# A change to a kernel

A Trainium2 kernel in raw Bass. Each change is traced through the code before it is run; then its result is given, and at the end why.

## The inputs

From the reference program:

~~~python
D_MODEL = 1024
BATCH = 1
SEQ = 512
DEPTH = 1
GRID_W = 64
CTX_LEN = 256
D_A = D_MODEL
HEAD_A = 64
H_A = D_A // HEAD_A
R_W = 64
R_A = 64
R_G = 128
SHIFT_W = 3
GN_EPS = 64e-5
D_B = D_MODEL
CHUNK = 128
G_B = 8
C_B = D_B // G_B
N_EXP = 16
CAP_FACTOR = 2
D_FF = 2 * D_MODEL
N_RWKV = 3 * D_A + 2 * R_W + 2 * R_A + R_G
N_IN = N_RWKV + 2 * D_B + 2 * D_MODEL
ALPHA = (2 * DEPTH) ** 0.25
BETA = (8 * DEPTH) ** -0.25
LN_EPS = 1e-5
_first_inputs = first_inputs
_narrow_inputs = first_inputs
DEPTH_2 = 2
N_EVEN = (DEPTH_2 + 1) // 2
N_ODD = DEPTH_2 // 2
EPS = 1e-6
DA_HEADS = 4
DA_HEAD_DIM = 64
DA_WIDTH = DA_HEADS * 2 * DA_HEAD_DIM
Q_BLOCK = 128
T5_BUCKETS = 32
T5_MAX_DIST = 128
LRU_WIDTH = D_MODEL // 2
LRU_BLOCKS = 8
LRU_BLOCK = LRU_WIDTH // LRU_BLOCKS
CONV_W = 4
CONV_PAD = (2, 1)
LRU_C = 8.0
EVEN_IN = 4 * DA_WIDTH + 2 * LRU_WIDTH
EVEN_MIX = DA_WIDTH + LRU_WIDTH
NA_HEADS = 16
NA_HEAD_DIM = 64
NA_WIDTH = NA_HEADS * NA_HEAD_DIM
NA_WIN_R = 8
NA_WIN_C = 16
def setup_inputs(seed=0):
    out = dict(first_inputs(seed))
    for name, value in second_inputs(seed + 1).items():
        if name != "x":
            out[name + "_2"] = value
    return out
def setup_inputs(seed=0):
    import zlib
    import numpy as np
    out = dict(_drawn_inputs(seed))
    spreads = {}
    factors = {'ada_b_2': 6.959,
     'norm_g_2': 8.0,
     'final_g_2': 8.519,
     't5_table_2': 8.0,
     'da_lam_2': 8.0,
     'da_subln_g_2': 8.0,
     'lru_conv_b_2': 8.0,
     'lru_w_a_2': 3.358,
     'lru_b_a_2': 47.69,
     'lru_b_x_2': 8.0,
     'na_rpb_2': 8.0}
    for name, (base, spread) in spreads.items():
        noise = np.random.default_rng([zlib.crc32(name.encode()), seed]).standard_normal(out[name].shape)
        drawn = base * np.exp(spread * noise) if base else spread * noise
        out[name] = __import__('jax').numpy.asarray(drawn.astype(out[name].dtype))
    for name, factor in factors.items():
        out[name] = (out[name] * factor).astype(out[name].dtype)
    return out
~~~

## The kernel

This version passes the check below. Parts that the changes do not touch are left out, as marked.

~~~python
from contextlib import ExitStack
import concourse.bass as bass
import numpy as np
from concourse import mybir
F32 = mybir.dt.float32
ALU = mybir.AluOpType
ACT = mybir.ActivationFunctionType
AX = mybir.AxisListType
P = 128
T, TC, D = 512, 256, 1024
TA = T + TC
KT = D // P
NX, NC_ = T // P, TC // P
# ... lines 14 to 34 left out
        self.bank = [stack.enter_context(nc.psum_tensor(f"bank{i}", [P, 512], F32)) for i in range(8)]
# ... lines 36 to 52 left out
def start_at_one(sp, sems):
    for sem in sems.values():
        sp.sem_inc(sem, 1)
class Conditioning:
    W = 512
    def __init__(self, k, s, name, chunks, ring, row_banks, mod_bank):
# ... lines 59 to 62 left out
        self.w_in = [k.sem(f"{name}_w{i}") for i in range(len(ring))]
        self.used, self.row_moved, self.turned, self.added = (k.sem(f"{name}_{x}") for x in "used row_moved turned added".split())
    def load(self, sp, i):
# ... lines 66 to 68 left out
        sp.dma_start(self.ring[i % R].rearrange("p (j n) -> p j n", j=KT),
                     w.rearrange("(p j) n -> p j n", j=KT)[:, :, c:c + self.W]).then_inc(self.w_in[i % R], 16)
    def product(self, pe, i):
        k, R = self.k, len(self.ring)
        pe.wait_ge(self.w_in[i % R], 16 * (i // R + 1))
# ... lines 74 to 101 left out
def idle_products(pe, k, o, n):
    per = o.shape[1] // P
    for _ in range(n):
        pe.matmul(o.rearrange("p (a c) -> p a c", a=per), k.ident[:], k.ident[:].unsqueeze(1).to_broadcast([P, per, P]),
                  start=True, stop=True, skip_group_check=True)
class WeighedSums:
# ... lines 108 to 117 left out
        self.own = None
    def load(self, sp, i):
        w, c, _ = self.chunks[i]
# ... lines 121 to 125 left out
    def weigh(self, dve, i):
        own = self.own = self.own or Steps(dve, self.steps)
        _, _, which = self.chunks[i]
# ... lines 129 to 161 left out
def stage_modulated_norm(k, hT, w_low, low_loaded, masks, sc):
# ... lines 163 to 165 left out
    S = {n: k.sem("n1_" + n) for n in names}
    own_d, own_p = k.sem("n1_dve"), k.sem("n1_pool")
    with ExitStack() as s, nc.Block() as block:
# ... lines 169 to 194 left out
        def _(sp):
# ... lines 196 to 205 left out
            sp.dma_start(w_low, A["w_in"][0, :, 3 * D:N_RWKV].rearrange("(j p) n -> p j n", p=P)).then_inc(low_loaded, 16)
            copy_scan_masks(sp, masks)
        @block.gpsimd
        def _(pool):
# ... lines 210 to 223 left out
        def _(act):
# ... lines 225 to 253 left out
        def _(dve):
# ... lines 255 to 295 left out
        def _(pe):
            def turn(t):
                pe.wait_ge(S["normed"], t + 1)
                for half in range(2):
                    n = 2 * t + half
                    if n >= 4:
                        pe.wait_ge(S["evicted"], n - 3)
                    for j in range(4):
                        c = (4 * half + j) * P
                        last = pe.transpose(k.bank[TURN_BANK[n % 4]][:, j * P:j * P + P], xt[:, t, c:c + P], k.ident[:])
                    last.then_inc(S["turned"], 1)
# ... lines 307 to 310 left out
            turn(0)
            turn(1)
            cond.product(pe, 1)
            turn(2)
            turn(3)
# ... lines 316 to 320 left out
            turn(4)
            turn(5)
# ... lines 323 to 336 left out
STEPS = TA // HEAD
CTX_STEPS = TC // HEAD
LEVELS = 5
MASK_COPIES = 3
def scan_masks(k, s):
    return dict(
# ... lines 343 to 347 left out
        made=k.sem("masks_made"),
        copied=k.sem("masks_copied"),
    )
def make_scan_masks(pool, own, m):
# ... lines 352 to 361 left out
    def keep(view, base, pattern, mult, fill=0.0, op=ALU.is_ge):
        return own.then(pool.affine_select(out=view, in_=view, compare_op=op, fill=fill, base=base,
                                           pattern=pattern, channel_multiplier=mult))
# ... lines 365 to 379 left out
    pool.sem_inc(m["made"], 1)
def copy_scan_masks(sp, m):
    lower, upper = slice(0, HEAD), slice(HEAD, P)
    sp.wait_ge(m["made"], 1)
# ... lines 384 to 416 left out
def stage_scan(k, hT, w_low, low_loaded, th, da, sg, ya, spare, m, first_chunk, first_loaded, loose, h_scale):
    nc, A = k.nc, k.A
    bank = k.bank
# ... lines 420 to 423 left out
    S = {n: k.sem("scan_" + n) for n in names}
# ... lines 425 to 430 left out
    with ExitStack() as s:
# ... lines 432 to 476 left out
        w_rkv = A["w_in"][0, :, 0:3 * D].rearrange("(i p) (s n c) -> p i s n c", p=P, s=3, n=KT)
# ... lines 478 to 512 left out
        def _(pe):
# ... lines 514 to 586 left out
            def scores(j, n):
# ... lines 588 to 591 left out
                z = sc.take(pe, "score", j, n)[:].rearrange("p (n d l t) -> p n d l t", n=2, d=2, l=2)
# ... lines 593 to 597 left out
                sc.fill(last, "score", j, n)
# ... lines 599 to 633 left out
            def product(j, g, l, sj, before, n):
                inverse, values, keys = live(j), live(sj) and before is not None and before >= CTX_STEPS, n is not None and n < STEPS - 1 and live(sj)
                if inverse:
                    product_ready(j, g, l)
                if values:
                    values_ready(sj, before)
                for q in range(8):
# ... lines 641 to 644 left out
                    if values and q not in (5, 6):
# ... lines 646 to 701 left out
            def right_ready(j, n):
# ... lines 703 to 710 left out
                sc.settled(pe, "score", j, n // 2 * 2 if n < CTX_STEPS else n)
# ... lines 712 to 726 left out
            def right_side_beside_scores(j, n, tj, tn):
                if live(j):
                    right_ready(j, n)
                if live(tj):
                    if tn == CTX_STEPS:
                        scores_ready(tj, 1)
                    o = sc.take(pe, "score", tj, tn)
# ... lines 734 to 740 left out
                if live(tj):
                    sc.fill(scored, "score", tj, tn)
# ... lines 743 to 975 left out
        def _(sp):
# ... lines 977 to 1022 left out
            sp.dma_start(first_chunk[:], A["w_in"][0, :, MERGE_V:MERGE_V + 512].rearrange("(j p) n -> p j n", p=P)).then_inc(first_loaded, 16)
# ... lines 1024 to 1026 left out
        def _(act):
# ... lines 1028 to 1069 left out
            def part_moved(j, g):
                if not live(j):
                    return
                if g == 0:
                    sc.settled(act, "score", j, 0)
                    sc.settled(act, "score", j, 2)
                else:
                    for n in range(4 * g, 4 * g + 4):
                        sc.settled(act, "score", j, n)
# ... lines 1079 to 1247 left out
        def _(pool):
# ... lines 1249 to 1319 left out
        def _(dve):
# ... lines 1321 to 1399 left out
            def parts(j, n):
                if not live(j):
                    return
                z = sc.read(dve, "score", j, n)
# ... lines 1404 to 1414 left out
                sc.free(last, "score", j, n)
# ... lines 1416 to 1588 left out
def stage_merge(k, hT, ya, x1, retired, first_chunk, first_loaded, ring1, u, ys, gates, xn, aff, ring, w_in_ex, loose, lt, iota_i, iota):
    nc, A = k.nc, k.A
    bank = k.bank
    U0, V0, G0 = N_RWKV, MERGE_V, N_RWKV + 2 * D
    w_in = lambda c: A["w_in"][0, :, c:c + 512]
    chunks = [w_in(V0), w_in(V0 + 512), w_in(U0), w_in(U0 + 512)] + [w_in(G0 + 512 * i) for i in range(4)]
    for name in ("w_branch_a", "w_branch_b", "w_out"):
        chunks += [A[name][0, :, 512 * i:512 * i + 512] for i in range(2)]
    made_ahead = [t for t, _ in AHEAD]
# ... lines 1598 to 1622 left out
    names = """x_in sgu_in ln1_in w_turned w_moved made moved_act moved_dve v_normed stats std iota_made iota_done lt_made row_mm row_moved
        diag_made l_stats l_std r_stats r_std sc2_made rows_mm rows_moved router_in normed turned turn_moved logits shifted e_done""".split()
    S = {n: k.sem("mg_" + n) for n in names}
    w_loaded = [first_loaded, k.sem("mg_w1"), k.sem("mg_w2")]
    own_d = k.sem("mg_dve")
    with ExitStack() as s, nc.Block() as block:
# ... lines 1629 to 1649 left out
        sw = gates[:, 0:2, :].rearrange("p a (g q) -> p (a g) q", q=P)
        xt = gates[:, 0:2 * NX, :].rearrange("p (n a) t -> p n (a t)", n=NX)
        @block.gpsimd
        def _(pool):
# ... lines 1654 to 1660 left out
        def _(sp):
            for c, src in enumerate(chunks):
# ... lines 1663 to 1670 left out
                if c > 2:
                    sp.wait_ge(S["made"], made_of_chunk[before_in_slot[c]])
# ... lines 1673 to 1684 left out
            sp.wait_ge(S["made"], at["y", NX - 1] + 1)
            load_expert_chunk(sp, expert_chunks(A), ring, w_in_ex, 0, EX_EARLY)
            sp.wait_ge(S["made"], at["y", 2 * NX - 1] + 1)
# ... lines 1688 to 1691 left out
        def _(pe):
            mm = pe.matmul
            def turn(t):
                pe.wait_ge(S["normed"], t + 1)
                if t == 0:
                    pe.wait_ge(S["rows_moved"], 4)
                    pe.wait_ge(S["row_moved"], 2)
                else:
                    pe.wait_ge(S["turn_moved"], 2 * t)
                for half in range(2):
                    for j in range(4):
                        c = (4 * half + j) * P
                        last = pe.transpose(bank[TURN[half]][:, j * P:j * P + P], xn[:, t, c:c + P], k.ident[:])
                    last.then_inc(S["turned"], 1)
# ... lines 1706 to 1714 left out
            for i, (kind, n, c) in enumerate(outs):
# ... lines 1716 to 1721 left out
                if i < len(AHEAD):
                    pe.sem_inc(S["made"], 1)
# ... lines 1724 to 1770 left out
                last.then_inc(S["made"], 1)
                for q in conds_turned.get(i, ()):
                    cond.to_channels(pe, q)
                if kind == "y":
# ... lines 1775 to 1777 left out
                    if h == 1 and t >= 1:
                        turn(t - 1)
# ... lines 1780 to 1782 left out
            turn(NX - 1)
# ... lines 1784 to 1786 left out
        def _(act):
            for i, (kind, n, _) in enumerate(outs):
                if mover[i] != "act":
                    continue
                act.wait_ge(S["made"], i + 1)
# ... lines 1792 to 1795 left out
                else:
                    dst, fn = gates[:, n, :], ACT.Sigmoid
# ... lines 1798 to 1833 left out
        def _(dve):
# ... lines 1835 to 1843 left out
            def stats(x, tiles):
                for t in tiles:
# ... lines 1846 to 1848 left out
                for t in tiles:
                    dve.bn_aggr(mv[:, t, :], st[:, t]).then_inc(S["stats"], 1)
            def norm(x, tiles, n_std, done):
                dve.wait_ge(S["std"], n_std)
                own.last(dve.reciprocal(rs[:, tiles[0]:tiles[-1] + 1], rs[:, tiles[0]:tiles[-1] + 1]))
                for t in tiles:
                    own.then(dve.tensor_scalar(x[:, t, :], x[:, t, :], mv[:, t, 0:1], rs[:, t:t + 1], ALU.subtract, ALU.mult))
                own.settle()
                for t in tiles:
                    own.then(dve.tensor_tensor(x[:, t, :], x[:, t, :], gain[:, 0, :], ALU.mult))
                own.settle()
                for t in tiles:
# ... lines 1861 to 1893 left out
            for i, (kind, n, _) in enumerate(outs):
# ... lines 1895 to 1903 left out
                dve.wait_ge(S["made"], i + 1)
# ... lines 1905 to 1910 left out
                elif kind == "a":
                    dve.wait_ge(S["moved_act"], 32)
                    dve.wait_ge(S["moved_dve"], nth[at["mix", n]])
                    dve.tensor_tensor(u[:, n, :], gates[:, n, :], o, ALU.mult).then_inc(S["moved_dve"], 1)
                elif kind == "b":
                    own.last(dve.tensor_tensor(gates[:, KT + n, :], gates[:, KT + n, :], o, ALU.mult))
                    dve.tensor_tensor(u[:, n, :], u[:, n, :], gates[:, KT + n, :], ALU.add).then_inc(S["moved_dve"], 1)
# ... lines 1918 to 1939 left out
def norm_rows(dve, own, x, st, mv, rs, stats, std, n_std, center=True):
# ... lines 1941 to 1951 left out
EX_RING, EX_EARLY = 8, 5
# ... lines 1953 to 1958 left out
def load_expert_chunk(sp, chunks, ring, w_in, q, i):
    w, e, a = chunks[i]
    slot = (q * EX_CHUNKS + i) % EX_RING
    sp.dma_start(ring[slot], w[q, e, a]).then_inc(w_in[slot], 16)
def stage_experts(k, x1, xn, aff, lt, iota, ring, w_in, ev_w, ev_loaded, even_counters):
    nc, A, bank = k.nc, k.A, k.bank
    PAIRS, RING, CHUNKS, NF = N_EXP // 2, EX_RING, EX_CHUNKS, D_FF // 512
# ... lines 1966 to 1968 left out
    S = {n: k.sem("ex_" + n) for n in names}
    own_d = k.sem("ex_dve")
    chunks = expert_chunks(A)
    with ExitStack() as s, nc.Block() as block:
# ... lines 1973 to 2000 left out
        def _(sp):
            for q in range(PAIRS):
                for i in range(CHUNKS):
# ... lines 2004 to 2006 left out
                    if n >= RING:
                        sp.wait_ge(S["used"], n - RING + 1)
                        load_expert_chunk(sp, chunks, ring, w_in, q, i)
# ... lines 2010 to 2016 left out
        def _(pool):
# ... lines 2018 to 2020 left out
        def _(pe):
# ... lines 2022 to 2034 left out
            def both(q, i, outs, lhs, width, first, last):
                nth = q * CHUNKS + i
                for e in range(2):
                    pe.wait_ge(w_in[(nth + e) % RING], 16 * ((nth + e) // RING + 1))
# ... lines 2039 to 2084 left out
            for q in range(PAIRS):
# ... lines 2086 to 2112 left out
                more = q < PAIRS - 1
                if more:
                    gather(q + 1, 0)
                turn_hidden(q, 0)
                if more:
                    gather(q + 1, 1)
                    turn_places(q + 1)
                for f in range(NF):
                    if f < NF - 1:
                        if f == 0 and more:
                            pe.wait_ge(S["place_moved"], q + 2)
                        if f == 1 and more:
                            pe.wait_ge(S["gx_moved"], part_no(q + 1, 0))
                        if f == 2 and more:
# ... lines 2127 to 2145 left out
        def _(act):
# ... lines 2147 to 2195 left out
        def _(dve):
# ... lines 2197 to 2299 left out
DA_HEADS, LRU_C, LAM_INIT = 4, 8.0, 0.8 - 0.6
NEVER = -1e30
def t5_starts():
    n = np.arange(1, T).astype(np.float32)
    large = 8 + (np.log(n / np.float32(8)) / np.float32(np.log(16.0)) * np.float32(8)).astype(np.int32)
    b = np.where(n < 8, n.astype(np.int32), np.minimum(large, 15))
    return [0] + [int(n[np.argmax(b == i)]) for i in range(1, 16)] + [T]
EVEN_COUNTERS = """tab_in bias_stored bias_in lam_in prep small_in row_made zeroed
    bd_in proj xb_moved gb_moved ga_moved qkv_moved conv_done gate_mm gates_done a_done tanh_done root_in root_done u_done
    logits scored top_done e_done attn_done attn_turned attnT_moved pv square std o_done o_turned a_mixed b_mixed""".split()
ODD_COUNTERS = """rpb_in zeroed outer_made table_made table_stored mask_made mask_copied bias_masked proj qk_moved v_moved g_moved
    logits scored top_done e_done p_done turned pT_moved pv mixed""".split()
def stage_even_mixer(k, hT, mixT, w, w_loaded, retired, x, ahead, S):
    nc, A, bank = k.nc, k.A, k.bank
    ORDER = EV_ORDER
    own_d, own_p = k.sem("ev_dve"), k.sem("ev_pool")
    E = {n: k.sem("eo_" + n) for n in "w_in row_mm row_moved made gated added square root normed turned moved_a moved_d gain_made h_even h_odd".split()}
    own_e = k.sem("eo_dve")
# ... lines 2318 to 2324 stand in the diff
    w_in = even_columns(A)
    starts = t5_starts()
    with ExitStack() as s, nc.Block() as block:
        tab = k.sb("t5_tab", [DA_HEADS, 32], s)
        xn = k.sb("eo_xn", [P, NX, D], s)
        skew = xn[:].rearrange("p n d -> p (n d)")[:, 0:DA_HEADS * 7 * P].rearrange("p (h c) -> p h c", h=DA_HEADS)
        out_w = k.sb("eo_w", [P, 2, KT, 512], s)
        row = k.sb("eo_row", [P, 2, 512], s)
        gated = k.sb("eo_gated", [P, 2, 512], s)
        rows = gated[0:DA_HEADS].rearrange("p a n -> p (a n)")
        squares = k.sb("eo_ss", [P, NX], s)
        rms_eps = k.sb("eo_eps", [P, 1], s)
        rms_gain = k.sb("eo_gain", [P, KT], s)
        bias = k.sb("t5_bias", [P, DA_HEADS, 7 * P], s)
        lam4 = k.sb("lam4", [P, 4, HEAD], s)
        lam2 = k.sb("lam2", [P, 2], s)
# ... lines 2341 to 2370 left out
        def _(sp):
            def gates(j):
                sp.wait_ge(S["gate_mm"], 1 + j * 4)
                for g, name in enumerate(("lru_w_a_2", "lru_w_x_2")):
                    blocks = A[name][0].rearrange("r (n b) c d -> n b r c d", b=2)
                    for r in range(2):
                        for b in range(2):
                            e = slice(HEAD * b, HEAD * b + HEAD)
                            sp.dma_start(bd[e, 2 * g + r, e], blocks[j, b, r]).then_inc(S["bd_in"], 16)
# ... lines 2380 to 2384 left out
            sp.dma_start(skew, bass.AP(bias_rows, 0, [[1, P], [2 * T, DA_HEADS], [1, 7 * P]])).then_inc(S["bias_in"], 16)
            sp.wait_ge(S["zeroed"], 1 + 1)
            gates(0)
            for h in range(2):
                sp.dma_start(out_w[:, h], A["even_w_out_2"][0][:, 512 * h:512 * h + 512].rearrange("(j p) n -> p j n", p=P)).then_inc(E["w_in"], 16)
            for j in range(1, DA_HEADS):
                for turn, i in enumerate(ORDER):
                    sp.wait_ge(S["proj"], 1 + (j - 1) * 6 + turn + 1)
                    sp.dma_start(w[:, i], w_in[j, i]).then_inc(w_loaded[i], 16)
                gates(j)
            sp.wait_ge(S["proj"], 1 + DA_HEADS * 6)
# ... lines 2396 to 2398 left out
        def _(pool):
# ... lines 2400 to 2405 left out
            for b in range(16):
                lo, hi = starts[b], starts[b + 1] - 1
                own.then(pool.tensor_copy(rows[:, T - 1 + lo:T + hi], tab[:, b:b + 1].to_broadcast([DA_HEADS, hi - lo + 1])))
                lo = max(lo, 1)
                if hi >= lo:
                    own.then(pool.tensor_copy(rows[:, T - 1 - hi:T - lo], tab[:, 16 + b:17 + b].to_broadcast([DA_HEADS, hi - lo + 1])))
# ... lines 2412 to 2418 left out
            with pool.Fori(0, 4) as j:
                own = Steps(pool, own_p, j * OWN_P + start)
# ... lines 2421 to 2430 left out
                assert own.n == OWN_P, own.n
        @block.tensor
        def _(pe):
            mm = pe.matmul
            def project(t, turn, half):
                c, o = ORDER[turn], bank[turn % 2]
                if half == 0:
                    if turn >= 2:
                        tenant = ("xb_moved", "gb_moved", "ga_moved")[turn - 2] if turn < 5 else "qkv_moved"
                        pe.wait_ge(S[tenant], 1 + (t + 1 if turn < 5 else t * 3 + 1))
                    elif not isinstance(t, int) or t:
                        pe.wait_ge(S["qkv_moved"], 1 + t * 3 - 1 + turn)
                    pe.wait_ge(w_loaded[c], t * 16 + 16)
                for i in range(4 * half, 4 * half + 4):
                    if turn == 0 and isinstance(t, int) and t == 0:
# ... lines 2446 to 2454 left out
            def score(j, n):
                if n == 0:
                    pe.wait_ge(S["qkv_moved"], 1 + j * 3 + 2)
                pe.wait_ge(S["scored"], 1 + j * 8 + 2 * n)
                for m in range(2):
                    h = slice(HEAD * m, HEAD * m + HEAD)
                    mm(bank[2 + m][:], q[h, n * P:n * P + P], kk[h, :], start=True, stop=True).then_inc(S["logits"], 1)
            def turn(j, n):
                pe.wait_ge(S["attn_done"], 1 + j * 4 + n + 1)
                if n == 0:
                    pe.wait_ge(S["a_mixed"], 1 + j)
                else:
                    pe.wait_ge(S["attnT_moved"], 1 + j * 4 + n)
                for c in range(NX):
                    last = pe.transpose(bank[4][:, c * P:c * P + P], attn[:, n % 2, c * P:c * P + P], k.ident[:])
                last.then_inc(S["attn_turned"], 1)
            def values(j, n):
                pe.wait_ge(S["attnT_moved"], 1 + j * 4 + n + 1)
                if n == 0:
                    pe.wait_ge(S["qkv_moved"], 1 + j * 3 + 3)
                    pe.wait_ge(S["o_done"], 1 + j * 4)
                for c in range(NX):
                    last = mm(bank[5][:, n * P:n * P + P], attnT[:, n % 2, c * P:c * P + P], v[:, c, :],
                              start=(c == 0), stop=(c == NX - 1))
                last.then_inc(S["pv"], 1)
            def gates(j, first):
                if first == 0:
                    pe.wait_ge(S["bd_in"], 1 + j * 128 + 128)
                    pe.wait_ge(S["conv_done"], 1 + j + 1)
                for g in range(first, first + 2):
                    pe.wait_ge(S["gates_done"], 1 + j * 4 + max(g - 1, 0))
                    mm(bank[6 + g % 2][:], bd[:, g, :], xc[:], start=True, stop=True).then_inc(S["gate_mm"], 1)
            def output(i, channels):
                t, h = i // 2, i % 2
                for j in channels:
                    last = mm(bank[OUT_BANK[i]][:], mixT[:, j, t * P:t * P + P], out_w[:, h, j, :], start=(j == READY[0]), stop=(j == AFTER_A))
                return last
            def output_ahead(point):
# ... lines 2493 to 2507 stand in the diff
                            project(j + 1, *halves.pop(0))
                        else:
# ... lines 2510 to 2515 stand in the diff
                        gates(j, 0)
                    if n + 1 < NX:
                        go_on(1)
                        score(j, n + 1)
# ... lines 2520 to 2525 stand in the diff
                    score(j + 1, 0)
                values(j, NX - 1)
                go_on(1)
                if not more:
                    pe.wait_ge(S["b_mixed"], 1 + DA_HEADS)
                    for i in range(4):
                        output(i, (AFTER_B,))
                pe.wait_ge(S["o_done"], 1 + j * 4 + 4)
                for n in range(NX):
                    last = pe.transpose(bank[4][:, n * P:n * P + P], o[:, n, :], k.ident[:])
                last.then_inc(S["o_turned"], 1)
            for i in range(6):
                for half in range(2):
                    project(0, i, half)
                if i == 1:
                    for h in range(2):
# ... lines 2542 to 2544 left out
                        last.then_inc(E["row_mm"], 1)
            pe.wait_ge(E["row_moved"], 2)
            score(0, 0)
            with pe.Fori(0, DA_HEADS - 1) as j:
                step(j, True)
            step(DA_HEADS - 1, False)
            def turn_rows(t):
                pe.wait_ge(E["normed"], t + 1)
                if t:
                    pe.wait_ge(E["moved_a"], 4 * t)
                    pe.wait_ge(E["moved_d"], 4 * t)
                for half in range(2):
                    for j in range(4):
                        c = (4 * half + j) * P
# ... lines 2559 to 2569 stand in the diff
            turn_rows(1)
            pe.wait_ge(E["gated"], 2)
            output(7, (*READY, AFTER_B, AFTER_A)).then_inc(E["made"], 1)
            turn_rows(2)
            pe.wait_ge(E["gated"], 4)
            for h in range(2):
                for j in range(4):
                    mm(bank[6 + h][:, j * P:j * P + P], k.mod[:, ODD_OUT_ROW + 4 * h + j, 2:3].to_broadcast([P, P]), k.ident[:], start=True, stop=True)
            turn_rows(3)
            idle_products(pe, k, bank[OUT_BANK[0]][:], 2)
        @block.scalar
        def _(act):
            f = act.activation
            for j in range(0, KT, 2):
                f(hT[:, j, :], bank[j][:], ACT.Identity, scale=k.rms_gain[:, j:j + 1], bias=k.mod[:, 48 + j, 2:3]).then_inc(E["h_even"], 1)
            act.wait_ge(S["prep"], 1 + 1)
            f(lam2[:], lam2[:], ACT.Exp).then_inc(S["small_in"], 1)
            act.wait_ge(S["prep"], 1 + 2)
            f(sp_t[:, 1, :], sp_t[:, 0, :], ACT.Exp, scale=-1.0).then_inc(S["small_in"], 1)
            act.wait_ge(S["prep"], 1 + 3)
            f(sp_t[:, 3, :], sp_t[:, 2, :], ACT.Ln).then_inc(S["small_in"], 1)
            act.wait_ge(S["zeroed"], 1 + 3)
            def move_xb(t):
                act.wait_ge(S["proj"], 1 + t * 6 + 1)
                act.wait_ge(S["conv_done"], 1 + t)
                f(xp[:, 2:2 + T], bank[0][:], ACT.Copy).then_inc(S["xb_moved"], 1)
            def move_gb(t):
                act.wait_ge(S["proj"], 1 + t * 6 + 2)
                f(mixT[:, DA_HEADS + t, :], bank[1][:], ACT.Silu).then_inc(S["gb_moved"], 1)
            def move_ga(t):
                act.wait_ge(S["proj"], 1 + t * 6 + 3)
                f(mixT[:, t, :], bank[0][:], ACT.Silu).then_inc(S["ga_moved"], 1)
            def gates(j):
                act.wait_ge(S["u_done"], 1 + j)
                act.wait_ge(S["b_mixed"], 1 + j)
                for g in range(4):
                    act.wait_ge(S["gate_mm"], 1 + j * 4 + g + 1)
                    f(gate[:, g, :], bank[6 + g % 2][:], ACT.Sigmoid, bias=cols[:, 5 + g:6 + g]).then_inc(S["gates_done"], 1)
                act.wait_ge(S["gates_done"], 1 + j * 4 + 4)
                for d in range(2):
                    f(a[:, d, :], gate[:, d, :], ACT.Exp, scale=cols[:, 9 + d:10 + d]).then_inc(S["a_done"], 1)
                for d in range(2):
                    f(th[:, d, :], gate[:, d, :], ACT.Tanh, scale=cposj[:, d:d + 1]).then_inc(S["tanh_done"], 1)
            def weigh(j, n):
                act.wait_ge(S["top_done"], 1 + j * 4 + n + 1)
                for m in range(2):
                    f(l[:, n % 2, m, :], l[:, n % 2, m, :], ACT.Exp, bias=top[:, n % 2, m:m + 1],
                      accum_out=total[:, n % 2, m:m + 1]).then_inc(S["e_done"], 1)
            def moved(j, n):
                act.wait_ge(S["attn_turned"], 1 + j * 4 + n + 1)
                act.wait_ge(S["pv"], 1 + j * 4 + max(n - 1, 0))
                f(attnT[:, n % 2, :], bank[4][:], ACT.Copy).then_inc(S["attnT_moved"], 1)
            def step(j, more):
                weigh(j, 0)
                if more:
                    move_xb(j + 1)
                weigh(j, 1)
                moved(j, 0)
                if more:
                    move_gb(j + 1)
                gates(j)
                weigh(j, 2)
                moved(j, 1)
                if more:
                    move_ga(j + 1)
                weigh(j, 3)
                moved(j, 2)
                act.wait_ge(S["root_in"], 1 + j + 1)
                f(th[:], th[:], ACT.Sqrt, bias=tiny[:, 0:1]).then_inc(S["root_done"], 1)
                moved(j, 3)
                act.wait_ge(S["o_done"], 1 + j * 4)
                act.wait_ge(S["pv"], 1 + j * 4 + 4)
                for n in range(NX):
                    if n:
                        act.wait_ge(S["square"], 1 + j * 4 + n)
                    f(junk[:], bank[5][:, n * P:n * P + P], ACT.Square, accum_out=ss[:, n:n + 1]).then_inc(S["square"], 1)
                act.wait_ge(S["square"], 1 + j * 4 + 4)
                f(ss[:], ss[:], ACT.Sqrt, scale=1.0 / P, bias=eps[:, 0:1]).then_inc(S["std"], 1)
            move_xb(0)
            move_gb(0)
            move_ga(0)
            with act.Fori(0, DA_HEADS - 1) as j:
                step(j, True)
            step(DA_HEADS - 1, False)
# ... lines 2654 to 2674 left out
        def _(dve):
# ... lines 2676 to 2699 left out
            own.last(tt(sp_t[:, 0, :], sp_t[:, 0, :], sp_t[:, 2, :], ALU.mult))
            own.last(tt(sp_t[:, 3, :], sp_t[:, 3, :], sp_t[:, 0, :], ALU.add))
            own.last(ts(sp_t[:, 0, :], lam, -1.0, 0.0, ALU.mult, ALU.max))
            own.last(tt(sp_t[:, 3, :], sp_t[:, 3, :], sp_t[:, 0, :], ALU.add))
            own.then(ts(cneg[:, 0, :], sp_t[:, 3, :], -LRU_C, None, ALU.mult))
            own.then(ts(cneg[:, 1, :], sp_t[:, 3, :], LRU_C, None, ALU.mult))
            own.then(tt(neglam[:], lam2[:, 1:2], lam2[:, 0:1], ALU.subtract))
            own.settle()
            own.last(ts(neglam[:], neglam[:], LAM_INIT, None, ALU.subtract))
            for h in range(2):
                dve.wait_ge(E["row_mm"], h + 1)
                dve.tensor_copy(row[:, h, :], bank[2 + h][:]).then_inc(E["row_moved"], 1)
            dve.wait_ge(S["bias_in"], 1 + 16)
            for h in range(DA_HEADS):
                own.then(dve.tensor_copy(bias[:, h, :], skew[:, h, ::-1]))
            def move(t, i):
                dve.wait_ge(S["proj"], 1 + t * 6 + 4 + i)
                dve.tensor_copy((q[:], kk[:], v[:].rearrange("p n c -> p (n c)"))[i], bank[(3 + i) % 2][:]).then_inc(S["qkv_moved"], 1)
            for i in range(3):
                move(0, i)
            start = own.n
            def score(own, j, n):
                view = bias[:, j, T - P - n * P:2 * T - P - n * P]
                for m in range(2):
                    dve.wait_ge(S["logits"], 1 + j * 8 + 2 * n + m + 1)
                    stt(l[:, n % 2, m, :], bank[2 + m][:], HEAD ** -0.5, view, ALU.mult, ALU.add).then_inc(S["scored"], 1)
                dve.wait_ge(S["scored"], 1 + j * 8 + 2 * n + 2)
                own.last(dve.tensor_reduce(top[:, n % 2, :], l[:, n % 2], AX.X, ALU.max))
                ts(top[:, n % 2, :], top[:, n % 2, :], -1.0, None, ALU.mult).then_inc(S["top_done"], 1)
            def weigh(own, j, n):
                t = total[:, n % 2, :]
                dve.wait_ge(S["e_done"], 1 + j * 8 + 2 * n + 2)
                own.last(dve.reciprocal(t, t))
                own.then(tt(t[:, 1:2], t[:, 1:2], neglam[:], ALU.mult))
                if n >= 2:
                    dve.wait_ge(S["attn_turned"], 1 + j * 4 + n - 1)
                own.last(ts(attn[:, n % 2, :], l[:, n % 2, 0, :], t[:, 0:1], None, ALU.mult))
                stt(attn[:, n % 2, :], l[:, n % 2, 1, :], t[:, 1:2], attn[:, n % 2, :], ALU.mult, ALU.add).then_inc(S["attn_done"], 1)
            def convolve(own, j):
                pick = lambda view: view.rearrange("p (w t) -> p t w", t=4)[:, j, :]
                dve.wait_ge(S["gates_done"], 1 + j * 4)
                dve.wait_ge(S["tanh_done"], 1 + j * 2)
                own.then(dve.tensor_copy(cols[:, 0:5], pick(k.cols2[:, 0:20])))
                own.then(dve.tensor_copy(cols[:, 5:9], pick(k.cols2[:, 20:36])))
                own.then(dve.tensor_copy(cols[:, 9:11], pick(cneg[:, 0, :])))
                own.last(dve.tensor_copy(cposj[:], pick(cneg[:, 1, :])))
                dve.wait_ge(S["xb_moved"], 1 + j + 1)
                dve.wait_ge(S["u_done"], 1 + j)
                own.last(ts(xc[:], xp[:, 0:T], cols[:, 0:1], cols[:, 4:5], ALU.mult, ALU.add))
                own.last(stt(xc[:], xp[:, 1:1 + T], cols[:, 1:2], xc[:], ALU.mult, ALU.add))
                own.last(stt(xc[:], xp[:, 2:2 + T], cols[:, 2:3], xc[:], ALU.mult, ALU.add))
                stt(xc[:], xp[:, 3:3 + T], cols[:, 3:4], xc[:], ALU.mult, ALU.add).then_inc(S["conv_done"], 1)
            def recur(own, j):
                dve.wait_ge(S["u_done"], 1 + j + 1)
                own.then(dve.tensor_tensor_scan(gate[:, 0, :], a[:, 0, :], u[:, 0, :], 0.0, ALU.mult, ALU.add))
                own.last(dve.tensor_tensor_scan(gate[:, 1, ::-1], a[:, 1, ::-1], u[:, 1, ::-1], 0.0, ALU.mult, ALU.add))
                own.last(tt(gate[:, 0, :], gate[:, 0, :], gate[:, 1, :], ALU.add))
                dve.wait_ge(S["gb_moved"], 1 + j + 1)
                tt(mixT[:, DA_HEADS + j, :], gate[:, 0, :], mixT[:, DA_HEADS + j, :], ALU.mult).then_inc(S["b_mixed"], 1)
            def step(j, more):
                own = Steps(dve, own_d, j * OWN_D + start)
                score(own, j, 0)
                convolve(own, j)
                for n in range(NX):
                    if n + 1 < NX:
                        score(own, j, n + 1)
                    weigh(own, j, n)
                    if more and n >= 2:
                        move(j + 1, n - 2)
                recur(own, j)
                dve.wait_ge(S["std"], 1 + j + 1)
                dve.wait_ge(S["o_turned"], 1 + j)
                own.last(dve.reciprocal(ss[:], ss[:]))
                for n in range(NX):
                    ts(o[:, n, :], bank[5][:, n * P:n * P + P], ss[:, n:n + 1], None, ALU.mult).then_inc(S["o_done"], 1)
                if more:
                    dve.wait_ge(S["pv"], 1 + j * 4 + 4)
                    move(j + 1, 2)
                dve.wait_ge(S["o_turned"], 1 + j + 1)
                dve.wait_ge(S["ga_moved"], 1 + j + 1)
                stt(mixT[:, j, :], bank[4][:], subln[:, 0:1], mixT[:, j, :], ALU.mult, ALU.mult).then_inc(S["a_mixed"], 1)
                assert own.n == OWN_D, own.n
            with dve.Fori(0, DA_HEADS - 1) as j:
                step(j, True)
            step(DA_HEADS - 1, False)
            def add_output(i):
                t, c = i // 2, slice(512 * (i % 2), 512 * (i % 2) + 512)
                dve.wait_ge(E["made"], i + 1)
                tt(gated[:, i % 2, :], bank[OUT_BANK[i]][:], row[:, i % 2, :], ALU.mult).then_inc(E["gated"], 1)
                dve.wait_ge(E["gated"], i + 1)
                tt(x[:, t, c], x[:, t, c], gated[:, i % 2, :], ALU.add).then_inc(E["added"], 1)
            def normalise(t):
                dve.wait_ge(E["root"], t + 1)
                tail.last(dve.reciprocal(squares[:, t:t + 1], squares[:, t:t + 1]))
                ts(xn[:, t, :], x[:, t, :], squares[:, t:t + 1], None, ALU.mult).then_inc(E["normed"], 1)
            def move_turned(t):
                for j in range(4, KT):
                    dve.wait_ge(E["turned"], 2 * t + 2)
                    dst, src = placed(t, j)
# ... lines 2799 to 2824 left out
def stage_odd_mixer(k, hT, mixT, w, w_loaded, x, out, S):
    nc, A, bank = k.nc, k.A, k.bank
    PAIRS, SPAN = NA_HEADS // 2, 2 * QUERY_COLS
    bias_in = [k.sem(f"na_bias_in{p}") for p in range(2)]
    own_d, own_p = k.sem("na_dve"), k.sem("na_pool")
    E = {n: k.sem("no_" + n) for n in "w_in gain_in row_moved made gated added first_square offset square root scaled stored".split()}
    own_e = k.sem("no_dve")
    OUT_BANK = (2, 3, 0, 1, 4, 5, 6, 7)
    READY, LAST = tuple(range(KT - 1)), KT - 1
    OWN_D = 16
# ... lines 2835 to 2845 left out
    w_in = odd_columns(A)
    with ExitStack() as s, nc.Block() as block:
# ... lines 2848 to 2868 left out
        def _(sp):
# ... lines 2870 to 2873 left out
            def columns(j):
                for i in range(4):
                    sp.wait_ge(S["proj"], 1 + (j - 1) * 4 + i + 1)
                    sp.dma_start(w[:, i], w_in[j, i]).then_inc(w_loaded[i], 16)
# ... lines 2878 to 2887 left out
            for j in range(1, PAIRS):
                columns(j)
                biases(j, j % 2)
                if j == 1:
                    for h in range(2):
                        sp.dma_start(out_w[:, h], A["odd_w_out_2"][0][:, 512 * h:512 * h + 512].rearrange("(j p) n -> p j n", p=P)).then_inc(E["w_in"], 16)
# ... lines 2894 to 2900 left out
        def _(pool):
# ... lines 2902 to 2932 left out
        def _(pe):
# ... lines 2934 to 2955 left out
            def score(j, p, n):
                if n == 0:
                    pe.wait_ge(S["qk_moved"], 1 + j * 2 + 2)
                pe.wait_ge(S["scored"], 1 + j * 8 + 2 * n)
                for h in range(2):
                    c = slice(HEAD * h, HEAD * h + HEAD)
                    mm(bank[h][:, 0:width(n)], q[c, p, n * P:n * P + P], kk[c, p, keys_of(n)], start=True, stop=True).then_inc(S["logits"], 1)
            def turn(j, n):
                for h in range(2):
                    pe.wait_ge(S["p_done"], 1 + j * 8 + 2 * n + h + 1)
                    pe.wait_ge(S["pT_moved"], 1 + j * 8 + 2 * max(n - 1, 0) + (h + 1 if n else 0))
                    for c, (at, size, _, half) in enumerate(CHUNKS[n]):
                        o, keys = bank[4 + h][rows_of(half), c * P:c * P + P], l[:, n % 2, h, at:at + size]
                        if half is None:
                            last = pe.transpose(o, keys, k.ident[:])
                        else:
                            last = mm(o, keys, k.ident[:], start=True, stop=True)
                    last.then_inc(S["turned"], 1)
            def values(j, p, n):
                pe.wait_ge(S["pT_moved"], 1 + j * 8 + 2 * n + 2)
                pe.wait_ge(S["mixed"], 1 + j * 4 + max(n - 1, 0))
                pe.wait_ge(S["v_moved"], 1 + j + 1)
                k.hold(pe, "pe")
                for c, (_, _, tile, half) in enumerate(CHUNKS[n]):
                    for h in range(2):
                        e = slice(HEAD * h, HEAD * h + HEAD)
                        last = mm(bank[6 + n % 2][e, 0:P], v[rows_of(half), p, tile, e], pT[rows_of(half), n % 2, h, c * P:c * P + P],
                                  start=(c == 0), stop=(c == 1), skip_group_check=True)
                last.then_inc(S["pv"], 1)
            def output(i, channels):
                t, h = i // 2, i % 2
                for j in channels:
                    last = mm(bank[OUT_BANK[i]][:], mixT[:, j, t * P:t * P + P], out_w[:, h, j, :], start=(j == 0), stop=(j == LAST))
                return last
            def output_ahead(point):
                if point == 0:
# ... lines 2992 to 2994 left out
                    pe.wait_ge(E["w_in"], 32)
                for piece in range(2 * point, 2 * point + 2):
                    if piece < KT:
                        output(piece // 4, READY[2 * (piece % 4):2 * (piece % 4) + 2])
# ... lines 2999 to 3002 left out
            def pair(j, p, more=True):
                for n in range(NX):
                    if more:
# ... lines 3006 to 3008 left out
                    if n:
                        values(j, p, n - 1)
                    if more:
                        project(j + 1, n, 1)
                    if n + 1 < NX:
                        score(j, p, n + 1)
                    turn(j, n)
                if more:
                    score(j + 1, 1 - p, 0)
                values(j, p, NX - 1)
            score(0, 0, 0)
# ... lines 3020 to 3023 left out
            pair(PAIRS - 1, 1, more=False)
            pe.wait_ge(S["scored"], 1 + PAIRS * 8)
            output(2, READY)
            pe.wait_ge(S["mixed"], 1 + PAIRS * 4)
            for i in range(3):
                output(i, (LAST,)).then_inc(E["made"], 1)
            for i in range(3, 2 * NX):
                if i == 4:
                    pe.wait_ge(S["pT_moved"], 1 + PAIRS * 8)
                output(i, (*READY, LAST)).then_inc(E["made"], 1)
        @block.scalar
        def _(act):
# ... lines 3036 to 3061 left out
            def pair(j, p, more=True):
                weigh(j, 0)
                for n in range(NX):
                    if more and n == 3:
                        act.wait_ge(S["mixed"], 1 + j * 4)
                        move_g(j + 1, 1 - p)
                    if more and n == 2:
# ... lines 3069 to 3077 left out
            pair(PAIRS - 1, 1, more=False)
# ... lines 3079 to 3093 left out
        def _(dve):
# ... lines 3095 to 3111 left out
            def score(own, j, p, n):
                for h in range(2):
                    dve.wait_ge(S["logits"], 1 + j * 8 + 2 * n + h + 1)
                    dve.wait_ge(S["turned"], 1 + j * 8 + (2 * (n - 2) + h + 1 if n >= 2 else 0))
                    z = l[:, n % 2, h, 0:width(n)]
                    stt(z, bank[h][:, 0:width(n)], HEAD ** -0.5, masked[:, p, h, FORM[n], 0:width(n)], ALU.mult, ALU.add).then_inc(S["scored"], 1)
                    dve.wait_ge(S["scored"], 1 + j * 8 + 2 * n + h + 1)
                    own.last(dve.tensor_reduce(top[:, n % 2, h:h + 1], z, AX.X, ALU.max))
                    ts(top[:, n % 2, h:h + 1], top[:, n % 2, h:h + 1], -1.0, None, ALU.mult).then_inc(S["top_done"], 1)
# ... lines 3121 to 3134 left out
            def first_score(own, j, p):
                dve.wait_ge(S["bias_masked"], 1 + j * 6 + 6)
                score(own, j, p, 0)
            def pair(j, p, more=True):
                own = Steps(dve, own_d, j * OWN_D + ahead.n)
                normal(own, j, 0)
                for n in range(NX):
                    if n:
                        mix(j, p, n - 1)
                    if more and n < 2:
                        move_qk(j + 1, 1 - p, n)
                    if n + 1 < NX:
                        score(own, j, p, n + 1)
                        normal(own, j, n + 1)
                if more:
                    first_score(own, j + 1, 1 - p)
                    assert own.n == OWN_D, own.n
# ... lines 3152 to 3158 left out
            pair(PAIRS - 1, 1, more=False)
            def add_output(i):
                t, c = i // 2, slice(512 * (i % 2), 512 * (i % 2) + 512)
                dve.wait_ge(E["made"], i + 1)
# ... lines 3163 to 3183 left out
def two_block_program(nc, A, out):
    with ExitStack() as stack:
# ... lines 3186 to 3192 left out
        with ExitStack() as moe:
# ... lines 3194 to 3209 left out
            gates = k.sb("gates", [P, 2 * KT, T], moe)
            xn = gates[:, 0:KT, :].rearrange("p (n a) t -> p n (a t)", n=NX)
# ... lines 3212 to 3216 left out
            ring = [slot(2), slot(0), slot(1), flat(gates[:, KT:2 * KT, :]), flat(ys[:]), slot(3), flat(ring1[:]), flat(u[:])]
            w_in = [k.sem(f"ex_w{i}") for i in range(EX_RING)]
            stage_merge(k, hT, ya, x, of_scan, first_chunk, first_loaded, ring1, u, ys, gates, xn, aff, ring, w_in, arena[:, KT * TA:2 * SLOT], lt, iota_i, iota)
# ... lines 3220 to 3224 left out
            stage_experts(k, x, xn, aff, lt, iota, ring, w_in, ev_w, ev_loaded, even_counters)
# ... lines 3226 to 3245 left out
~~~

## The check

Each version is built for the chip and then run in the instruction-level simulator with its race detector on. The run must end, and the outputs must be finite and agree with the reference within bounds. A version can fail by a data race, a semaphore race, a deadlock, NaN or inf, wrong values, a read of memory that it has not written, or a refusal by the build. The simulator fills memory that was never written with NaN and refuses most reads of bytes that still belong to an earlier tile. The race detector takes semaphore waits and drains, with what follows from them, as order. Queue order serves between TensorE's matmuls and transposes, except in the row-tile case below; on another engine it does not order a compute instruction's write after an earlier compute instruction's read, whatever the distance. It also counts as data races, when nothing orders them, two engines on one PSUM bank and 32-partition quadrant, reads included; two matmuls from different row tiles of one tiling mode into one bank and quadrant; and two Pool instructions in which different Q7 cores both read or both write the same 16 partitions, the cores being counted from each operand's start partition. A wait on an engine's compute instruction covers its earlier compute instructions. Most reads of SBUF or PSUM bytes last written under another tensor's name are refused, padding included.

## Change 1, to the kernel above

~~~diff
--- before.py
+++ after.py
@@ -2318,7 +2318,7 @@
     odd_loaded, odd_counters = [k.sem(f"na_w{i}") for i in range(4)], {}
     OUT_ROW, RMS, ODD_OUT_ROW = 48 + 2 * KT, 48 + 24, 48 + 24 + 2 * KT
     OUT_BANK = (0, 1, 6, 7, 2, 3, 0, 1)
-    READY, AFTER_B, AFTER_A = (0, 1, 2, 4, 5, 6), 7, 3
+    READY, AFTER_B, AFTER_A = (0, 4, 1, 5, 2, 6), 7, 3
     OWN_D, OWN_P = 27, 3
     W = T + 2 + 1
     bias_rows = nc.dram_tensor("t5_rows_dram", [DA_HEADS, 2 * T], F32)
@@ -2493,15 +2493,24 @@
                 i, at = point // 3, 2 * (point % 3)
                 if point == 0:
                     pe.wait_ge(S["qkv_moved"], 1 + DA_HEADS * 3)
+                    pe.wait_ge(S["a_mixed"], 1 + DA_HEADS - 2)
+                    pe.wait_ge(S["b_mixed"], 1 + DA_HEADS - 2)
+                    pe.wait_ge(E["w_in"], 32)
+                if point == 2:
                     pe.wait_ge(S["a_mixed"], 1 + DA_HEADS - 1)
                     pe.wait_ge(S["b_mixed"], 1 + DA_HEADS - 1)
-                    pe.wait_ge(E["w_in"], 32)
                 if point == 6:
                     pe.wait_ge(S["gates_done"], 1 + DA_HEADS * 4)
                 output(i, READY[at:at + 2])
             def step(j, more):
                 halves = [(i, h) for i in range(6) for h in range(2)]
                 points = list(range(12))
+                between = [(i, c) for i in (4, 5) for c in READY][:10]
+                def fill_wait(n):
+                    if not more:
+                        for _ in range(n):
+                            i, c = between.pop(0)
+                            output(i, (c,))
                 def go_on(n):
                     for _ in range(n):
                         if more:
@@ -2510,6 +2519,8 @@
                             output_ahead(points.pop(0))
                 for n in range(NX):
                     go_on(1)
+                    if n == 2:
+                        fill_wait(2)
                     if n:
                         values(j, n - 1)
                     if n == 1:
@@ -2520,6 +2531,7 @@
                         if n == 1:
                             gates(j, 2)
                         go_on(1)
+                        fill_wait((4, 1, 3)[n])
                     turn(j, n)
                 go_on(1)
                 if more:
@@ -2559,11 +2571,11 @@
                         last = pe.transpose(bank[4 + half][:, j * P:j * P + P], xn[:, t, c:c + P], k.ident[:])
                     last.then_inc(E["turned"], 1)
             pe.wait_ge(S["scored"], 1 + DA_HEADS * 8)
-            output(4, (*READY, AFTER_B))
+            output(4, (AFTER_B,))
             pe.wait_ge(S["a_mixed"], 1 + DA_HEADS)
             for i in range(5):
                 output(i, (AFTER_A,)).then_inc(E["made"], 1)
-            output(5, (*READY, AFTER_B, AFTER_A)).then_inc(E["made"], 1)
+            output(5, (*READY[4:], AFTER_B, AFTER_A)).then_inc(E["made"], 1)
             turn_rows(0)
             pe.wait_ge(E["gated"], 1)
             output(6, (*READY, AFTER_B, AFTER_A)).then_inc(E["made"], 1)
~~~

### Trace

1. The hunks, in order.
- `READY` becomes `(0, 4, 1, 5, 2, 6)`, which alters the order of channels in `output` and the channel that carries `start`.
- `output_ahead`: point 0 waits for `a_mixed` and `b_mixed` at one head less, and point 2 waits for the old count. Banks 0, 1, 6 and 7, `mixT` and `out_w` are involved.
- `step` gains `between` (ten pairs over outputs 4 and 5) and `fill_wait(n)`, active only when `more` is false.
- `fill_wait(2)` is called at n == 2 after the first `go_on(1)`.
- `fill_wait((4, 1, 3)[n])` is called after the third `go_on(1)` of trips 0 to 2.
- The tail shortens: `output(4, (AFTER_B,))` and `output(5, (*READY[4:], AFTER_B, AFTER_A))`.

2. `READY` order. `start=(j == READY[0])` fires at channel 0 both before and after. `READY` is still the same set, so outputs 6 and 7 with `(*READY, AFTER_B, AFTER_A)` still begin with 0 and end with 3, which is `AFTER_A`, carrying `stop`. This closes.

3. Do the looser waits let a product read an unwritten `mixT` channel? Point 0 gives i=0, at=0, channels (0, 4). Point 1 gives at=2, channels (1, 5). Point 2 gives at=4, channels (2, 6). Counters are compared with a base of 1. At point 0, `a_mixed >= 1 + 4 - 2 = 3` means heads 0 and 1 are mixed, so channels 0 and 1 are final. `b_mixed >= 3` covers channels 4 and 5, from `mixT[:, DA_HEADS + j, :]`. Point 2 waits for 4, covering channels 2 and 6. All later points and fills follow point 2 on the queue. The reads are ordered.

4. Can these waits block? DVE raises `a_mixed` to 4 at the end of `step(2, True)`, before it starts step 3, and `b_mixed` earlier in the same step. PE's share of step 2 is complete before PE enters step 3, and `score(3, 0)` was issued at the end of PE's `step(2, True)`. Neither new wait depends on something PE issues later in step 3. `E["w_in"] >= 32` stays at point 0, ahead of every read of `out_w`. No cycle appears.

5. Count of the fills. `between` is (4,0) (4,4) (4,1) (4,5) (4,2) (4,6) (5,0) (5,4) (5,1) (5,5). Trip 0 takes 4. Trip 1 takes 1, (4,2). Trip 2 takes 2 first, (4,6) and (5,0), then 3, (5,4) (5,1) (5,5). The total is 10, so no pop from an empty list. Trip 3 has n + 1 = NX and takes none. The tail adds channel 7 for output 4, and `READY[4:]` = (2, 6) plus 7 and 3 for output 5. Each of the eight channels is issued once per output. As arithmetic on channels this is complete.

6. Which banks do the fills write? `OUT_BANK = (0, 1, 6, 7, 2, 3, 0, 1)`, a context line that the change leaves alone. `output(i, ...)` writes `bank[OUT_BANK[i]][:]`, so output 4 is bank 2 and output 5 is bank 3, all 128 partitions and 512 columns.

7. Who else has banks 2 and 3 at that time? `score` writes them: `mm(bank[2 + m][:], q[...], kk[h, :], start=True, stop=True).then_inc(S["logits"], 1)`. DVE reads them: `stt(l[:, n % 2, m, :], bank[2 + m][:], HEAD ** -0.5, view, ...).then_inc(S["scored"], 1)`. In the old text the first products into bank 2 came after `pe.wait_ge(S["scored"], 1 + DA_HEADS * 8)`, which is 33, the end of all score reads. The change moves ten products ahead of that wait.

8. Trip n=0 of `step(3, False)` by hand. Queue order on PE: point 0, point 1, `score(3, 1)`, point 2, fills (4,0) (4,4) (4,1) (4,5), `turn(3, 0)`. `score(3, 1)` waits `scored >= 1 + 24 + 2 = 27`, so the reads of row tile 0 are over; it then fills bank 2 and bank 3 with the logits of row tile 1 and raises `logits` to 1 + 24 + 4 = 29. Next, (4,0) writes bank 2 with `start=True`.

9. Is there a wait between that write and DVE's read of the row tile 1 logits? That read raises `scored` to 28. The waits PE meets after `score(3, 1)` and before the fill are point 2's `a_mixed >= 4` and `b_mixed >= 4`. Both are met at the end of DVE's step 2, before DVE reads any logits of step 3. `fill_wait` and `output` contain no wait. `turn(3, 0)`, which waits on `attn_done`, comes only after the fills. So nothing orders DVE's read of bank 2 before the PE write to bank 2.

10. Could it nevertheless be ordered the other way? DVE's read waits `logits >= 28` for m=0, which the score product itself provides; the fill increments nothing. Neither direction is ordered. The Trainium skill's PSUM page says a TensorE write and a VectorE access to one bank and quadrant together raise `PSUM_COLLISION`, so the accesses must be guarded by bank and quadrant. Here the same columns are touched as well.

11. Trips 1 and 2. After `score(3, 2)` the fill (4,2) goes into bank 2 without `start`, adding to logits that DVE is due to read. In trip 2, (4,6) and (5,0) come before `score(3, 3)`, in banks 2 and 3, after a point 6 whose wait is `gates_done >= 17` and not `scored`; then (5,4) (5,1) (5,5) follow `score(3, 3)` into bank 3. Each has the same exposure.

12. Values, apart from timing. The partial sum that trip 0 puts in bank 2 is destroyed by `score(3, 2)` with `start=True`, which per the skill's PSUM page clears the has_written bits of the whole bank and overwrites. After `score(3, 3)`, bank 2 holds logits, and the tail's `output(4, (AFTER_B,))` with `start=False` adds to them. Output 4 would thus be wrong on every schedule, and the same holds for output 5 in bank 3, since (5,0) precedes `score(3, 3)`.

13. Does an accumulation-group check refuse this first? `score` starts a group in bank 2 while output 4's has not stopped, and `skip_group_check=True` appears elsewhere. What that check tests, and when, is not in the printed lines, so the verdict does not rest on it.

14. Weighing. The channel counts and head waits hold. Banks 2 and 3 are still in use by the scores of the last head, and the fill after `score(3, 1)` writes bank 2 with nothing holding it behind DVE's read of those logits. This unordered pair comes before the wrong sums can reach an output, so the forecast is a data race on PSUM, with wrong values behind it.

Verdict before the run: it fails with a data race (chance of passing: 2 in 100).

### Result

The version failed with a data race.

~~~text
PsumBankConflict: PSUM bank conflict (core 0): DVE READ(bank2) and the earlier PE WRITE(bank2) both use PSUM bank 2, partitions 0-31, and nothing orders them: the earlier instruction is PE instruction #14989 and engine DVE is only synchronized with PE instructions through #14982.
Prior Instruction I-23480 :  PE Matmult out=[dt.float32@bank2_set:[[512, 128], [1, 512]]] in=[dt.float32@eo_w_set+2560:[[8192, 128], [1, 512]], dt.float32@arena_set+6912:[[16384, 128], [1, 128]]] start_tensor_calc=False stop_tensor_calc=False tile_size=(128, 128) tile_position=(0, 0) 
Current Instruction I-24225 : DVE TensorScalarPtr wait:S[ev_logits]>=28 out=[dt.float32@ev_l_set+1024:[[2048, 128], [1, 512]]] in=[dt.float32@bank2_set:[[512, 128], [1, 512]], 0.125, dt.float32@t5_bias_set+2944:[[3584, 128], [1, 512]]] op0=AluOpType.mult reverse0=False op1=AluOpType.add reverse1=False apply_transpose=False is_tensor_scalar_addr=False is_scalar_tensor_tensor=True is_tensor_tensor_scan=False negate_second_output=False  update:S[ev_scored]++1
~~~

## Trying a fix

Steps 8 and 9 found this. `eo_w_set+2560` is channel 5, so #14989 is fill (4,5); `ev_logits>=28` marks the read of row tile 1. Step 12's overwriting needs the fills after `score(3, 3)`, behind `scored >= 33`; the other banks are occupied.

~~~diff
--- before.py
+++ after.py
@@ -2509,4 +2509,5 @@
                 def fill_wait(n):
                     if not more:
+                        pe.wait_ge(S["scored"], 1 + DA_HEADS * 8)
                         for _ in range(n):
                             i, c = between.pop(0)
@@ -2520,6 +2521,6 @@
                 for n in range(NX):
                     go_on(1)
-                    if n == 2:
-                        fill_wait(2)
+                    if n == 3:
+                        fill_wait(4)
                     if n:
                         values(j, n - 1)
@@ -2532,5 +2533,6 @@
                             gates(j, 2)
                         go_on(1)
-                        fill_wait((4, 1, 3)[n])
+                        if n == 2:
+                            fill_wait(6)
                     turn(j, n)
                 go_on(1)
~~~

All ten products now follow the last score and its reads: six in trip 2, four in trip 3, so the tail's channels still complete outputs 4 and 5. The new wait could block, but DVE reaches `score(3, 3)` before `weigh(3, 2)`, needing only products and exponentials already issued. No later score overwrites banks 2 or 3. A hidden user of those banks is the remaining risk, a small one. Chance of passing: 92 in 100.

The patched version passed the check.

The run bears out the cure (not run on a chip): the wait holds every fill behind the last logits reads, and no score follows them. It gives up the fills of trips 0 and 1. "needing only products and exponentials already issued" is false: `convolve` also waits for `gates_done`, `tanh_done`, `xb_moved` and `u_done`. The new wait is safe all the same: `turn(3, 1)` has by then waited for `weigh(3, 1)`, directly after which DVE runs `score(3, 3)`. Putting all ten in trip 3, behind the `attn_done` wait of `turn(3, 2)`, would need no new wait; untested.

## Why change 1 failed

The rule comes from the race message and the skill's PSUM page: two engines on one bank and quadrant need an order between them, whoever comes first. Before the change the tail's `scored` wait supplied it for the first products of outputs 4 and 5. A chip would be harmed: a collision is possible, and by the code `score` with `start=True` discards the early sums anyway.

The trace in hindsight. Steps 7 to 9 decided it: banks 2 and 3 are shared with `score`, and no wait between `score(3, 1)` and the fills of trip 0 covers DVE's reads of those logits. The result bears out step 10.

Step 1 is false in "and the channel that carries `start`": `READY[0]` is 0 before and after, as step 2 says.

Step 11 is false in "Each has the same exposure". In trip 2, (4,6) and (5,0) come after `turn(3, 1)`, which waits `attn_done >= 1 + 12 + 1 + 1 = 15`. DVE raises that in `weigh(3, 1)`, after `score(3, 2)`, so its reads of the row tile 2 logits are over. The fill (4,2) and the three after `score(3, 3)` are exposed.

Step 12's lost sums follow from the code but were not seen in a run; the patched version issues no score after a fill. Step 13 left a refusal by the group check open; the failing version was built and reached the race detector.

To carry over. When products are moved ahead of a wait to fill idle time, look up their output bank and check, for each insertion point, that waits order them against every other engine's access to the same bank and quadrant, and that no later `start=True` product there discards the partial sum before it is moved out.
